# A change to a kernel

A Trainium2 kernel in raw Bass. Each change is traced through the code before it is run; then its result is given, and at the end why.

## The inputs

From the reference program:

~~~python
D_MODEL = 1024
BATCH = 1
SEQ = 512
DEPTH = 2
DEC_BATCH = 8
DEC_SEQ = 4
PAST_LEN = 4096
PAGE_SIZE = 128
H_A = 4
DK_A = 32
DV_A = 64
GATE_RANK_A = 16
GATE_TAU_A = 16.0
H_B = 4
E_B = 64
DV_B = 64
H_C = 4
DK_C = 128
DV_C = 128
D_MIX = H_A * DV_A + H_B * DV_B + H_C * DV_C
D_FF = 2688
CHUNK = 64
EPS = 1e-6
M_INIT = -1e30
NEG_BIG = -1e30
SPLIT_SIZES = (
    H_A * DK_A, H_A * DK_A, H_A * DV_A, H_A * DV_A, GATE_RANK_A,
    H_B * E_B, H_B * E_B, H_B * DV_B, H_B * DV_B,
    H_C * DK_C, H_C * DK_C, H_C * DV_C, H_C * DV_C, H_C, H_C,
)
D_IN = sum(SPLIT_SIZES)
kernel_name = "hybrid_gla_hgrn2_mlstm_decoder_step"
_drawn_inputs = setup_inputs
def setup_inputs(seed: int = 0) -> dict:
    key = jax.random.key(seed)
    ks = jax.random.split(key, 24)
    f32 = jnp.float32
    nrm = lambda k, shape, scale: scale * jax.random.normal(k, shape, f32)
    return {
        'x_prompt': nrm(ks[0], (BATCH, SEQ, D_MODEL), 1.0),
        'x_sample': nrm(ks[1], (DEC_BATCH, DEC_SEQ, D_MODEL), 1.0),
        'state_gla': nrm(ks[2], (DEPTH, DEC_BATCH, H_A, DK_A, DV_A), 1.0),
        'state_hgrn': nrm(ks[3], (DEPTH, DEC_BATCH, H_B, E_B, DV_B), 1.0),
        'state_mlstm_C': nrm(ks[4], (DEPTH, DEC_BATCH, H_C, DK_C, DV_C), 0.5),
        'state_mlstm_n': nrm(ks[5], (DEPTH, DEC_BATCH, H_C, DK_C), 0.5),
        'state_mlstm_m': 1.0 + nrm(ks[6], (DEPTH, DEC_BATCH, H_C), 0.5),
        'norm_gains': 1.0 + nrm(ks[7], (DEPTH, 6, D_MODEL), 0.05),
        'ffn1_w_gate': nrm(ks[8], (DEPTH, D_MODEL, D_FF), D_MODEL ** -0.5),
        'ffn1_w_up': nrm(ks[9], (DEPTH, D_MODEL, D_FF), D_MODEL ** -0.5),
        'ffn1_w_down': nrm(ks[10], (DEPTH, D_FF, D_MODEL), D_FF ** -0.5),
        'w_in': nrm(ks[11], (DEPTH, D_MODEL, D_IN), D_MODEL ** -0.5),
        'gla_w_lr': nrm(ks[12], (DEPTH, GATE_RANK_A, H_A * DK_A), GATE_RANK_A ** -0.5),
        'gla_b_lr': nrm(ks[13], (DEPTH, H_A * DK_A), 0.1),
        'gla_norm': 1.0 + nrm(ks[14], (DEPTH, DV_A), 0.05),
        'hgrn_lb_logits': nrm(ks[15], (DEPTH, H_B * E_B), 1.0),
        'hgrn_norm': 1.0 + nrm(ks[16], (DEPTH, DV_B), 0.05),
        'mlstm_i_bias': nrm(ks[17], (DEPTH, H_C), 0.1),
        'mlstm_f_bias': jnp.linspace(3.0, 6.0, H_C, dtype=f32)[None, :] + nrm(ks[18], (DEPTH, H_C), 0.1),
        'mlstm_norm': 1.0 + nrm(ks[19], (DEPTH, DV_C), 0.05),
        'w_out': nrm(ks[20], (DEPTH, D_MIX, D_MODEL), D_MIX ** -0.5),
        'ffn2_w_gate': nrm(ks[21], (DEPTH, D_MODEL, D_FF), D_MODEL ** -0.5),
        'ffn2_w_up': nrm(ks[22], (DEPTH, D_MODEL, D_FF), D_MODEL ** -0.5),
        'ffn2_w_down': nrm(ks[23], (DEPTH, D_FF, D_MODEL), D_FF ** -0.5),
    }
def setup_inputs(seed=0):
    import zlib
    import numpy as np
    out = dict(_drawn_inputs(seed))
    spreads = {}
    factors = {}
    for name, (base, spread) in spreads.items():
        noise = np.random.default_rng([zlib.crc32(name.encode()), seed]).standard_normal(out[name].shape)
        drawn = base * np.exp(spread * noise) if base else spread * noise
        out[name] = jnp.asarray(drawn.astype(out[name].dtype))
    for name, factor in factors.items():
        out[name] = (out[name] * factor).astype(out[name].dtype)
    return out
~~~

## The kernel

This version passes the check below. Parts that the changes do not touch are left out, as marked.

~~~python
from contextlib import ExitStack
import numpy as np
import concourse.bass as bass
from concourse import mybir
F32 = mybir.dt.float32
F32R = mybir.dt.float32r
U8 = mybir.dt.uint8
ALU = mybir.AluOpType
ACT = mybir.ActivationFunctionType
P = 128
NEG = -1e30
def program(nc, I, O):
    DEPTH, D, FF = I["ffn1_w_gate"].shape
    SEQ = I["x_prompt"].shape[1]
    NB, DS, _ = I["x_sample"].shape
    HA, DKA, DVA = I["state_gla"].shape[2:]
    HB, DKB, DVB = I["state_hgrn"].shape[2:]
    HC, DKC, DVC = I["state_mlstm_C"].shape[2:]
    RANK = I["gla_w_lr"].shape[1]
    NS = NB * DS
    T = SEQ + NS
    HT = T // 2
    DC = D // P
    FC = FF // P
    NCH = SEQ // P
# ... lines 26 to 30 left out
    CQ, CK, CV, CO = 14, 18, 22, 26
    NPROJ = 30
    LR_COL = AG * P + HA * DVA
    IF_COL = NPROJ * P + RANK
    RING, RAW, LEAD = 6, 3, 4
# ... lines 36 to 48 left out
    SCORE = [("diag", 0), ("diag_s", 0)]
    for r, h in enumerate(LEVELS):
        SCORE.append(("level", r))
        if 2 * h <= DS:
# ... lines 53 to 60 stand in the diff
        def at(name, shape, dtype, offset):
            return nc.alloc_sbuf_tensor_at(name, shape, dtype, offset=offset)
        def nbytes(shape, dtype):
            n = int(np.prod(shape[1:])) * (1 if dtype == U8 else 4)
            return (n + 31) // 32 * 32
        def new(name, shape, dtype=F32):
            off = top[0]
            top[0] += nbytes(shape, dtype)
            return at(name, shape, dtype, off)
        def sub(cursor, name, shape, dtype=F32):
            off = cursor[0]
            cursor[0] += nbytes(shape, dtype)
            assert cursor[0] <= cursor[1], name
            return at(name, shape, dtype, off)
        x = new("x", [P, DC, T])
        xn_at = top[0]
        xn_hi = new("xn_hi", [P, DC, T], F32R)
        xn_lo = new("xn_lo", [P, DC, T], F32R)
        xn_end = top[0]
        y_ffn = at("y_ffn", [P, DC, T], F32, xn_at)
        h_at = top[0]
        h_hi = new("h_hi", [P, FC, T], F32R)
        h_lo = new("h_lo", [P, FC, T], F32R)
        h_end = top[0]
# ... lines 85 to 88 left out
        gs = new("gs", [P, 3, T])
        acc = new("acc", [P, T])
        std = new("std", [P, T])
        rstd = new("rstd", [P, T])
        tmp_end = top[0]
        c1 = [h_at, h_end]
        proj = sub(c1, "proj", [P, NPROJ, T])
        qk_l = sub(c1, "qk_l", [P, 2, 2, T])
        ex_l = sub(c1, "ex_l", [P, 2, T])
        q_st = sub(c1, "q_st", [P, T])
        k_st = sub(c1, "k_st", [P, T])
# ... lines 100 to 105 stand in the diff
        par_raw = at("par_raw", [DEPTH * NPAR, P], F32, h_at + nbytes([P, NCH + 1, D], F32))
        tok_out = at("tok_out", [P, NCH + 1, D], F32, h_at)
        c2 = [xn_at, xn_end]
        scores = sub(c2, "scores", [P, 4, NCH * P])
        scores_s = sub(c2, "scores_s", [NS, 4, NS])
# ... lines 111 to 121 stand in the diff
        c3 = [tmp_at, tmp_end]
        row_g = sub(c3, "row_g", [HC, T])
        row_f = sub(c3, "row_f", [HC, T])
        row_m = sub(c3, "row_m", [HC, T])
        row_a = sub(c3, "row_a", [HC, T])
# ... lines 127 to 133 stand in the diff
        causal = new("causal", [P, P])
        causal_s = new("causal_s", [NS, NS])
        bmask = new("bmask", [NS, NB])
# ... lines 137 to 143 left out
        par = new("par", [P, NPAR])
        nrow = new("nrow", [NS + HC, P])
        n_s = new("n_s", [P, NS])
# ... lines 147 to 154 left out
        eps_t = new("eps_t", [P, 1])
# ... lines 156 to 163 left out
        ps = ctx.enter_context(nc.psum_tensor("ps", [P, 8, 512], F32))
        BLR_ROW, GN_ROW = 6 * DC, 6 * DC + 1
        sems = []
        def sem(name):
            s = ctx.enter_context(nc.semaphore(name))
            sems.append(s)
            return s
# ... lines 171 to 234 left out
        round_done = sem("round_done")
        round_read = sem("round_read")
        vexp_ready = sem("vexp_ready")
# ... lines 238 to 244 stand in the diff
        ms_arrived = sem("ms_arrived")
        c_val = sem("c_val")
# ... lines 247 to 253 stand in the diff
        state_stored = sem("state_stored")
        o_squared = sem("o_squared")
        o_ssq = sem("o_ssq")
        o_std = sem("o_std")
        o_norm = sem("o_norm")
        o_ln = sem("o_ln")
        o_gated = sem("o_gated")
        m_hi_ready = sem("m_hi_ready")
        m_ready = sem("m_ready")
        loop_sems = sems[first:]
        def pair(p):
            return ps[:, 2 * p:2 * p + 2, 0:HT]
        def halves(ap):
            return ap.rearrange("p (a n) -> p a n", a=2)
# ... lines 268 to 284 left out
        with nc.Block() as block:
# ... lines 286 to 412 left out
            def _(act):
                act.wait_ge(lb_step, 2 * DEPTH)
# ... lines 415 to 421 stand in the diff
            return AQ if ct == 0 else BQ + ct - 1
        def k_tile(ct):
# ... lines 424 to 430 left out
        def layer(l, block):
            @block.sync
            def _(sp):
# ... lines 434 to 469 left out
                for t0, count, shift in proj_groups():
# ... lines 471 to 474 left out
                    for s0, w0, nn in ((0, LR_COL, RANK), (32, IF_COL, HC), (64, IF_COL + HC, HC)):
                        sp.dma_start(small_raw[:, :, s0:s0 + nn],
                                     I["w_in"][bass.ds(l, 1), :, w0:w0 + nn].rearrange("a (c p) n -> p (a c) n", p=P)
                                     ).then_inc(small_arrived, 16)
                def load_out(q):
# ... lines 480 to 486 stand in the diff
                        sp.dma_start(O["gla_p"][bass.ds(l, 1)].rearrange("a b h k v -> (a b h k) v"),
                                     lin_st[:, 0, NCH - 1, :]).then_inc(state_stored, 16)
                        sp.dma_start(O["gla_s"][bass.ds(l, 1)].rearrange("a b h k v -> (h k) (a b) v"),
                                     s_lin[:, 0]).then_inc(state_stored, 16)
                    else:
                        h2 = slice(2 * ct - 2, 2 * ct)
                        sp.dma_start(O["hgrn_p"][bass.ds(l, 1), :, h2].rearrange("a b h k v -> (a b h k) v"),
                                     lin_st[:, ct, NCH - 1, :]).then_inc(state_stored, 16)
# ... lines 495 to 511 stand in the diff
                sp.dma_start(O["m_s"][bass.ds(l, 1)].rearrange("a b h -> h (a b)"), m_new[:],
                             allow_slow_non_contiguous=True).then_inc(state_stored, 16)
                sp.dma_start(O["m_p"][bass.ds(l, 1)].rearrange("a b h -> h (a b)"), m_ch[:, NCH:NCH + 1],
                             allow_slow_non_contiguous=True).then_inc(state_stored, 16)
                for q in range(LEAD + RAW, 2 * DC):
                    load_out(q)
# ... lines 518 to 524 stand in the diff
                def split(n, q, size):
                    m = size * P
                    pool.wait_ge(w_hi_ready, n + 1)
                    pool.tensor_tensor(w_lo[:, q % RING, 0:m], w_raw[:, q % RAW, 0:m],
                                       w_hi[:, q % RING, 0:m].bitcast(F32), ALU.subtract).then_inc(w_split, 1)
# ... lines 530 to 550 left out
                pool.tensor_tensor(small_lo[:], small_raw[:], small_hi[:].bitcast(F32), ALU.subtract).then_inc(small_split, 1)
                vi = 0
                for ct in range(NCT):
                    pool.wait_ge(round_read, ct * LIN + len(SCORE) + 1)
                    for hh, _, vt, c0 in heads(ct):
                        if vi >= 2:
                            pool.wait_ge(vexp_used, vi - 1)
                        half = v_exp[:, 512 * (vi % 2):512 * (vi % 2) + 512]
                        pool.tensor_tensor(half.rearrange("p (b v) -> p b v", v=DVA),
# ... lines 560 to 576 stand in the diff
                split_tiles(B_DN2, DC, 2, DOWN_BLOCKS, down_size, last=True)
                update_x(2, y_ffn, 2)
            @block.tensor
            def _(pe):
                pe.sem_inc(w_used, RING)
                def product(n, q, size, chunk0, chunks, dst, hi, lo, ready=None):
                    pe.wait_ge(w_split, n + 1 + RAW)
                    for c in range(size(q)):
# ... lines 585 to 588 left out
                        for a, w, z in ((0, w_hi, hi), (1, w_hi, hi), (0, w_hi, lo), (1, w_hi, lo), (0, w_lo, hi), (1, w_lo, hi)):
                            mm = pe.matmul(dst[:, a, :], w[:, q % RING, ws], z[:, k, a * HT:a * HT + HT],
# ... lines 591 to 593 left out
                def pre_sum(norm):
                    pe.wait_ge(x_summed, (DC - 1) * (norm + 1))
                    for a in range(2):
                        mm = pe.matmul(pair(3)[:, a, :], ones[:], acc[:, a * HT:a * HT + HT], start=True, stop=True)
# ... lines 598 to 665 left out
                def begin(k):
                    if k == 1:
                        pe.wait_ge(cols_kept, 3)
                    if k >= 2:
                        pe.wait_ge(round_read, k - 1)
                    return 4 * (k % 2)
                for ct in range(NCT):
# ... lines 673 to 701 left out
                    for hh, rows_, vt, c0 in heads(ct):
                        for c in range(NCH):
                            mm = pe.matmul(ps[rows_, b0, c * 64:c * 64 + 64], k_tok[:, c * P + rows_.start:c * P + rows_.stop],
# ... lines 705 to 708 left out
                    for hh, rows_, vt, c0 in heads(ct):
                        for c in range(NCH):
                            cs = slice(c * P, c * P + P)
                            dst = ps[c0:c0 + 64, b0 + hh, cs]
                            mm = pe.matmul(dst, v_tok[:, vt, c * P + c0:c * P + c0 + 64], scores[:, hh, cs],
                                           start=True, stop=(c == 0))
                            if c:
                                mm = pe.matmul(dst, lin_st[rows_, ct, c - 1, :], q_st[rows_, cs], start=False, stop=True)
                    mm.then_inc(round_done, 1)
# ... lines 718 to 722 left out
                    for hh, rows_, vt, c0 in heads(ct):
                        for b in range(NB):
                            mm = pe.matmul(ps[c0:c0 + 64, b0 + hh, b * DS:b * DS + DS], s_lin[rows_, ct, b, :],
                                           q_st[rows_, SEQ + b * DS:SEQ + b * DS + DS], start=True, stop=True)
                    mm.then_inc(round_done, 1)
                    b0 = begin(k0 + 4)
# ... lines 729 to 746 stand in the diff
                        pe.matmul(ps[:, b0, cs], k[:, cs], q[:, cs], start=True, stop=True)
                        pe.transpose(ps[:, b0 + 2, cs], k[:, cs], ident[:])
                        pe.transpose(ps[:, b0 + 3, cs], v[:, cs], ident[:])
# ... lines 750 to 765 stand in the diff
                        if c:
                            pe.matmul(ps[:, b0, cs], c_st[:, c - 1, :], q[:, cs], start=False, stop=True)
# ... lines 768 to 796 stand in the diff
                    for b in range(2):
                        product(B_OUT + 2 * t + b, B_OUT + 2 * j + b, four, 4 * b, DC, pair(j), xn_hi, xn_lo,
                                lambda k: pe.wait_ge(m_ready, k + 1))
# ... lines 800 to 806 left out
            def _(act):
# ... lines 808 to 886 left out
                for j in range(2):
                    act.activation(qk_l[:, j, 0, :], proj[:, BF + j, :], ACT.Ln, bias=1.0, scale=-1.0).then_inc(logf_ready, 1)
                act.wait_ge(cols_turned, 1)
                act.activation(wcol[:, 0:NCH * HC], ps[:, 6, 64:64 + NCH * HC], ACT.Exp).then_inc(cols_kept, 1)
                act.activation(wcol[0:NS, NCH * HC:], ps[0:NS, 6, 64 + NCH * HC:64 + (NCH + 1) * HC], ACT.Exp).then_inc(cols_kept, 1)
                for ct in range(NCT):
                    sc = 1.0 / TAU if ct == 0 else 1.0
                    for r, h in enumerate(LEVELS):
# ... lines 895 to 897 left out
                        act.activation(ex_l[:, g % 2, 0:end], ex_l[:, g % 2, 0:end], ACT.Exp, scale=sc).then_inc(expo_val, 1)
                        if r == 1:
# ... lines 900 to 910 stand in the diff
                    act.activation(enm[:, SEQ:T], ps[:, b0 + 3, 2 * NS:3 * NS], ACT.Exp, scale=-1.0).then_inc(c_val, 1)
                    act.wait_ge(round_read, k0 + 1)
                    act.wait_ge(wcol_ready, 1)
                    for c in range(NCH):
                        cs = slice(c * P, c * P + P)
# ... lines 916 to 949 stand in the diff
                tiles(act, DC, 3, out_tile)
# ... lines 951 to 956 left out
            def _(dve):
                dve.sem_inc(gate_scaled, 1)
                dve.sem_inc(up_read, 2)
                dve.sem_inc(h_ready, 3)
# ... lines 961 to 1068 left out
                def seqs(row, first=0, count=DS):
                    return row.rearrange("p (b n) -> p b n", n=DS)[:, :, first:first + count]
# ... lines 1071 to 1116 left out
                def choose(ct, i):
# ... lines 1118 to 1123 left out
                    for hh, _, _, _ in heads(ct):
                        if kind == "diag":
                            ins = dve.tensor_tensor(scores[:, hh, :].rearrange("p (c n) -> p c n", n=P),
                                                    ps[:, b0 + hh, :].rearrange("p (c n) -> p c n", n=P),
                                                    ident[:].unsqueeze(1).broadcast_to([P, NCH, P]), ALU.mult)
                        elif kind == "diag_s":
                            ins = dve.tensor_tensor(scores_s[:, hh, :], ps[0:NS, b0 + hh, 0:NS], ident[0:NS, 0:NS], ALU.mult)
# ... lines 1131 to 1143 left out
                for ct in range(NCT):
# ... lines 1145 to 1157 left out
                    for r in range(NL):
# ... lines 1159 to 1162 left out
                        if r == NL - 1:
                            dve.wait_ge(st_val, ct + 1)
                            dve.tensor_tensor(q_st[:], proj[:, q_tile(ct), :], e_st[:], ALU.mult)
                            dve.tensor_tensor(k_st[:], proj[:, k_tile(ct), :], k_st[:], ALU.mult).then_inc(st_scaled, 1)
# ... lines 1167 to 1170 left out
                            i += 1
                    k0 = ct * LIN + len(SCORE)
# ... lines 1173 to 1179 stand in the diff
                    ins.then_inc(round_read, 1)
                    b0 = 4 * ((k0 + 1) % 2)
                    dve.wait_ge(round_done, k0 + 2)
                    for c in range(NCH):
                        own = ps[:, b0, c * 64:c * 64 + 64]
# ... lines 1185 to 1189 left out
                    dve.sem_inc(round_read, 1)
# ... lines 1191 to 1201 left out
                    for hh, _, vt, c0 in heads(ct):
                        o = proj[c0:c0 + 64, v_tiles(ct)[vt], SEQ:T]
                        ins = dve.tensor_tensor(o, o, ps[c0:c0 + 64, b0 + hh, 0:NS], ALU.add)
                    ins.then_inc(round_read, 1)
# ... lines 1206 to 1208 left out
                    dve.wait_ge(round_done, k0 + 5)
                    dve.tensor_tensor(s_lin[:, ct], s_lin[:, ct], ps[:, b0, :].rearrange("p (b v) -> p b v", v=DVA),
                                      ALU.add).then_inc(round_read, 1)
                cn = [0]
                def cstep(ins):
# ... lines 1214 to 1222 stand in the diff
                                             causal[:].unsqueeze(1).broadcast_to([P, NCH, P]), ALU.mult, ALU.add)
# ... lines 1224 to 1243 stand in the diff
                        wo = wprev[:, c * P + P - 1:c * P + P]
                        if c == 0:
                            dve.tensor_copy(c_st[:, 0, :], own)
                            cstep(dve.tensor_copy(n_ch[:, 0:1], nown))
                        else:
                            dve.tensor_scalar(dmat[:, c * P:c * P + P], q[:, c * P:c * P + P], n_ch[:, c - 1:c], None, ALU.mult)
# ... lines 1250 to 1298 stand in the diff
                scale_y(1, y_mix)
                sum_x(2)
                ffn(1, B_UP2, B_DN2)
                rms_inverse(6)
                for c in range(DC + 1):
# ... lines 1304 to 1306 left out
                    if c and c % 2 == 0:
                        dve.wait_ge(y_scaled, 2 * DC + c)
                        dve.tensor_tensor(x[:, c - 1, :], x[:, c - 1, :], y_ffn[:, c - 1, :], ALU.add).then_inc(x_updated, 1)
# ... lines 1310 to 1314 left out
        with nc.Block() as block:
            @block.tensor
            def _(pe):
                for j in range(NCH + 1):
# ... lines 1319 to 1321 left out
                    for c in range(DC):
                        mm = pe.transpose(ps[0:w, 2 * (j % 4) + c // 4, (c % 4) * P:(c % 4) * P + P],
# ... lines 1324 to 1342 left out
def kernel(**inputs):
# ... lines 1344 to 1347 left out
    ins = {name: nc.dram_tensor("in_" + name, a.shape, F32, kind="ExternalInput").ap() for name, a in arrays.items()}
# ... lines 1349 to 1351 left out
        kind, group = name.rsplit("_", 1)
# ... lines 1353 to 1362 left out
~~~

## The check

Each version is built for the chip and then run in the instruction-level simulator with its race detector on. The run must end, and the outputs must be finite and agree with the reference within bounds. A version can fail by a data race, a semaphore race, a deadlock, NaN or inf, wrong values, a read of memory that it has not written, or a refusal by the build. The simulator fills memory that was never written with NaN and refuses most reads of bytes that still belong to an earlier tile. The race detector takes semaphore waits and drains, with what follows from them, as order. Queue order serves between TensorE's matmuls and transposes, except in the row-tile case below; on another engine it does not order a compute instruction's write after an earlier compute instruction's read, whatever the distance. It also counts as data races, when nothing orders them, two engines on one PSUM bank and 32-partition quadrant, reads included; two matmuls from different row tiles of one tiling mode into one bank and quadrant; and two Pool instructions in which different Q7 cores both read or both write the same 16 partitions, the cores being counted from each operand's start partition. A wait on an engine's compute instruction covers its earlier compute instructions. Most reads of SBUF or PSUM bytes last written under another tensor's name are refused, padding included.

## Change 1, to the kernel above

~~~diff
--- before.py
+++ after.py
@@ -53,8 +53,15 @@
             SCORE.append(("level_s", r))
     LIN = len(SCORE) + 5
     NCT = 3
-    CROUNDS = 5
-    NROUND = NCT * LIN + CROUNDS * HC
+    SEQUENCE = [("spread", 0), ("norm", 0), ("qk", 0), ("norm", 1)]
+    for h in range(HC):
+        more = h + 1 < HC
+        SEQUENCE += [("own", h), ("spread", h + 1) if more else ("norm", 2), ("out", h)]
+        SEQUENCE += [("qk", h + 1)] * more + [("samples", h)]
+    SEQUENCE.append(("norm", 3))
+    NROUND = NCT * LIN + len(SEQUENCE)
+    def place(kind, n):
+        return NCT * LIN + SEQUENCE.index((kind, n))
     with ExitStack() as ctx:
         top = [16512]
         NPAR = 6 * DC + 1 + 3
@@ -100,6 +107,11 @@
         e_st = sub(c1, "e_st", [P, T])
         bcum = sub(c1, "bcum", [P, NCT, T])
         small_raw = at("small_raw", [P, DC, 68], F32, c1[1] - nbytes([P, NCT, T], F32))
+        c4 = [h_at + nbytes([P, NPROJ, T], F32), h_end]
+        head_std = sub(c4, "head_std", [P, 4, T])
+        head_sq = sub(c4, "head_sq", [P, 3, T])
+        mix2 = [sub(c4, name, [P, T]) for name in ("dmat2", "wprev2", "enm2")]
+        s_c2 = sub(c4, "s_c2", [P, NB, DVC])
         y_mix = at("y_mix", [P, DC, T], F32, h_at)
         x_sq = at("x_sq", [P, DC, T], F32, h_at + nbytes([P, DC, T], F32))
         tok_in = at("tok_in", [P, NCH + 1, D], F32, h_at)
@@ -111,11 +123,10 @@
         v_tok = sub(c2, "v_tok", [P, 2, NCH * P])
         v_tok_s = sub(c2, "v_tok_s", [NS, 2, P])
         k_tok = sub(c2, "k_tok", [P, NCH * P])
-        k_tok_s = sub(c2, "k_tok_s", [NS, P])
+        k_tok_s = sub(c2, "k_tok_s", [NS, 2, P])
         v_exp = sub(c2, "v_exp", [NS, NB * P])
-        dmat = sub(c2, "dmat", [P, T])
-        wprev = sub(c2, "wprev", [P, T])
-        enm = sub(c2, "enm", [P, T])
+        mix1 = [sub(c2, name, [P, T]) for name in ("dmat1", "wprev1", "enm1")]
+        dmats, wprevs, enms = zip(mix1, mix2)
         c_st = sub(c2, "c_st", [P, NCH, P])
         lin_st = sub(c2, "lin_st", [P, NCT, NCH, DVA])
         pmat = scores
@@ -127,7 +138,7 @@
         row_mt = sub(c3, "row_mt", [HC, T])
         row_w = sub(c3, "row_w", [HC, T])
         s_lin = new("s_lin", [P, NCT, NB, DVA])
-        s_c = new("s_c", [P, NB, DVC])
+        s_cs = [new("s_c1", [P, NB, DVC]), s_c2]
         ident = new("ident", [P, P])
         ones = new("ones", [P, P])
         blk = new("blk", [P, P])
@@ -238,7 +249,7 @@
         vexp_used = sem("vexp_used")
         st_step = sem("st_step")
         slin_arrived = sem("slin_arrived")
-        sc_arrived = sem("sc_arrived")
+        sc_arrived = [sem("sc_arrived0"), sem("sc_arrived1")]
         n_arrived = sem("n_arrived")
         n_turned = sem("n_turned")
         n_kept = sem("n_kept")
@@ -247,7 +258,8 @@
         d_ready = sem("d_ready")
         tok_ready = sem("tok_ready")
         c_step = sem("c_step")
-        c_stored = sem("c_stored")
+        cp_stored = sem("cp_stored")
+        cs_stored = sem("cs_stored")
         den_abs = sem("den_abs")
         n_out_turned = sem("n_out_turned")
         n_out_kept = sem("n_out_kept")
@@ -415,7 +427,6 @@
                 for l in range(DEPTH):
                     act.activation(lb_e[:, l, :], lb_e[:, l, :], ACT.Exp).then_inc(lb_step, 1)
         KS = float(DKC) ** -0.5
-        KC0 = NCT * LIN
         O_TILES = [AV, AV + 1, BI, BI + 1, CV, CV + 1, CV + 2, CV + 3]
         GATE_TILES = [AG, AG + 1, BG, BG + 1, CO, CO + 1, CO + 2, CO + 3]
         def q_tile(ct):
@@ -480,7 +491,9 @@
                     load(B_OUT + q, B_OUT + q, four, rows(I["w_out"], 4 * (q % 2), 4 * (q % 2) + 4, (q // 2) * P))
                 for q in range(LEAD + RAW):
                     load_out(q)
-                cst = I["state_mlstm_C"]
+                def load_c(h):
+                    sp.dma_start(s_cs[h % 2][:], I["state_mlstm_C"][bass.ds(l, 1), :, h].rearrange("a b k v -> k (a b) v")
+                                 ).then_inc(sc_arrived[h % 2], 16)
                 for ct in range(NCT):
                     sp.wait_ge(round_read, (ct + 1) * LIN)
                     if ct == 0:
@@ -495,17 +508,18 @@
                         sp.dma_start(O["hgrn_s"][bass.ds(l, 1), :, h2].rearrange("a b h k v -> (h k) (a b) v"),
                                      s_lin[:, ct]).then_inc(state_stored, 16)
                     if ct == 0:
-                        sp.dma_start(s_c[:], cst[bass.ds(l, 1), :, 0].rearrange("a b k v -> k (a b) v")).then_inc(sc_arrived, 16)
+                        load_c(0)
+                load_c(1)
                 for h in range(HC):
-                    k0 = KC0 + h * CROUNDS
-                    if h:
-                        sp.wait_ge(c_stored, 32 * h)
-                        sp.dma_start(s_c[:], cst[bass.ds(l, 1), :, h].rearrange("a b k v -> k (a b) v")).then_inc(sc_arrived, 16)
-                    sp.wait_ge(round_read, k0 + 3)
+                    sp.wait_ge(round_read, place("own", h) + 1)
                     sp.dma_start(O["c_p"][bass.ds(l, 1), 0, h].rearrange("a k v -> (a k) v"),
-                                 c_st[:, NCH - 1, :]).then_inc(c_stored, 16)
-                    sp.wait_ge(round_read, k0 + 5)
-                    sp.dma_start(O["c_s"][bass.ds(l, 1), :, h].rearrange("a b k v -> k (a b) v"), s_c[:]).then_inc(c_stored, 16)
+                                 c_st[:, NCH - 1, :]).then_inc(cp_stored, 16)
+                    sp.wait_ge(round_read, place("samples", h) + 1)
+                    sp.dma_start(O["c_s"][bass.ds(l, 1), :, h].rearrange("a b k v -> k (a b) v"), s_cs[h % 2][:]
+                                 ).then_inc(cs_stored, 16)
+                    if h + 2 < HC:
+                        sp.wait_ge(cs_stored, 16 * (h + 1))
+                        load_c(h + 2)
                 sp.wait_ge(n_out_kept, 1)
                 sp.dma_start(O["n_s"][bass.ds(l, 1)].rearrange("a b h k -> (a b h) k"), nrow[0:NS, :]).then_inc(state_stored, 16)
                 sp.dma_start(O["n_p"][bass.ds(l, 1)].rearrange("a b h k -> (a b h) k"), nrow[NS:NS + HC, :]).then_inc(state_stored, 16)
@@ -518,7 +532,8 @@
                 load_up(B_UP2, I["ffn2_w_gate"], I["ffn2_w_up"])
                 load_down(B_DN2, I["ffn2_w_down"])
                 sp.wait_ge(state_stored, 16 * 10)
-                sp.wait_ge(c_stored, 32 * HC)
+                sp.wait_ge(cp_stored, 16 * HC)
+                sp.wait_ge(cs_stored, 16 * HC)
             @block.gpsimd
             def _(pool):
                 pool.sem_inc(w_split, RAW)
@@ -560,17 +575,21 @@
                                            v_tok_s[:, vt, c0:c0 + DVA].unsqueeze(1).broadcast_to([NS, NB, DVA]),
                                            bmask[:].unsqueeze(2).broadcast_to([NS, NB, DVA]), ALU.mult).then_inc(vexp_ready, 1)
                         vi += 1
+                def gated(j):
+                    o = proj[:, O_TILES[j], :]
+                    pool.wait_ge(o_squared, j + 1)
+                    pool.tensor_tensor(o, o, proj[:, GATE_TILES[j], :], ALU.mult).then_inc(o_gated, 1)
+                for j in range(4):
+                    gated(j)
                 for h in range(HC):
                     pool.wait_ge(tok_ready, h + 1)
                     pool.wait_ge(vexp_used, vi)
                     pool.tensor_tensor(v_exp[:].rearrange("p (b v) -> p b v", v=DVC),
-                                       v_tok_s[:, 0, :].unsqueeze(1).broadcast_to([NS, NB, DVC]),
+                                       v_tok_s[:, h % 2, :].unsqueeze(1).broadcast_to([NS, NB, DVC]),
                                        bmask[:].unsqueeze(2).broadcast_to([NS, NB, DVC]), ALU.mult).then_inc(vexp_ready, 1)
                     vi += 1
-                for j in range(DC):
-                    o = proj[:, O_TILES[j], :]
-                    pool.wait_ge(o_squared, j + 1)
-                    pool.tensor_tensor(o, o, proj[:, GATE_TILES[j], :], ALU.mult).then_inc(o_gated, 1)
+                for j in range(4, DC):
+                    gated(j)
                 split_tiles(B_OUT, DC, 3, 2, four)
                 update_x(1, y_mix)
                 split_tiles(B_UP2, FC, 3, 4, four)
@@ -729,18 +748,16 @@
                     for hh, rows_, vt, c0 in heads(ct):
                         vi = (0, 4, 6)[ct] + hh
                         pe.wait_ge(vexp_ready, vi + 1)
-                        pe.matmul(ps[rows_, b0, :], k_tok_s[:, rows_], v_exp[:, 512 * (vi % 2):512 * (vi % 2) + 512],
+                        pe.matmul(ps[rows_, b0, :], k_tok_s[:, 0, rows_], v_exp[:, 512 * (vi % 2):512 * (vi % 2) + 512],
                                   start=True, stop=True).then_inc(vexp_used, 1)
                     pe.wait_ge(vexp_used, (4, 6, 8)[ct])
                     pe.sem_inc(round_done, 1)
-                for h in range(HC):
-                    k0 = KC0 + h * CROUNDS
-                    b0 = begin(k0)
+                def spread(h, b0):
                     for n, row in enumerate((row_m, row_a, row_mt)):
                         pe.matmul(ps[:, b0 + n, 0:SEQ], sel[:, h, :], row[:, 0:SEQ], start=True, stop=True)
                         mm = pe.matmul(ps[:, b0 + 3, n * NS:n * NS + NS], sel[:, h, :], row[:, SEQ:T], start=True, stop=True)
                     mm.then_inc(round_done, 1)
-                    b0 = begin(k0 + 1)
+                def qk(h, b0):
                     q, k, v = proj[:, CQ + h, :], proj[:, CK + h, :], proj[:, CV + h, :]
                     for c in range(NCH):
                         cs = slice(c * P, c * P + P)
@@ -750,16 +767,16 @@
                     pe.matmul(ps[0:NS, b0 + 1, 0:NS], k[:, SEQ:T], q[:, SEQ:T], start=True, stop=True)
                     pe.transpose(ps[0:NS, b0 + 1, 64:64 + P], k[:, SEQ:T], ident[:])
                     pe.transpose(ps[0:NS, b0 + 1, 192:192 + P], v[:, SEQ:T], ident[:]).then_inc(round_done, 1)
-                    b0 = begin(k0 + 2)
-                    pe.wait_ge(round_read, k0 + 2)
+                def own(h, b0):
+                    pe.wait_ge(round_read, place("qk", h) + 1)
                     for c in range(NCH):
                         cs = slice(c * P, c * P + P)
                         pe.matmul(ps[:, b0, cs], k_tok[:, cs], v_tok[:, 0, cs], start=True, stop=True)
                         mm = pe.matmul(ps[:, b0 + 1, c:c + 1], k_tok[:, cs], ones[:, 0:1], start=True, stop=True)
                     mm.then_inc(round_done, 1)
-                    b0 = begin(k0 + 3)
-                    pe.wait_ge(round_read, k0 + 3)
-                    pe.wait_ge(sc_arrived, 16 * (h + 1))
+                def out(h, b0):
+                    q, dmat, s_c = proj[:, CQ + h, :], dmats[h % 2], s_cs[h % 2]
+                    pe.wait_ge(round_read, place("own", h) + 1)
                     for c in range(NCH):
                         cs = slice(c * P, c * P + P)
                         pe.matmul(ps[:, b0, cs], v_tok[:, 0, cs], pmat[:, 0, cs], start=True, stop=(c == 0))
@@ -768,29 +785,34 @@
                         pe.matmul(ps[:, b0 + 1, cs], ones[:], pmat[:, 0, cs], start=True, stop=(c == 0))
                         if c:
                             pe.matmul(ps[:, b0 + 1, cs], ones[:], dmat[:, cs], start=False, stop=True)
-                    pe.matmul(ps[:, b0 + 2, 0:NS], v_tok_s[:, 0, :], scores_s[:, 0, :], start=True, stop=True)
+                    pe.matmul(ps[:, b0 + 2, 0:NS], v_tok_s[:, h % 2, :], scores_s[:, 0, :], start=True, stop=True)
+                    pe.wait_ge(sc_arrived[h % 2], 16 * (h // 2 + 1))
                     for b in range(NB):
                         pe.matmul(ps[:, b0 + 2, 64 + b * DS:64 + b * DS + DS], s_c[:, b, :],
                                   q[:, SEQ + b * DS:SEQ + b * DS + DS], start=True, stop=True)
                     pe.matmul(ps[:, b0 + 3, 0:NS], ones[0:NS, :], scores_s[:, 0, :], start=True, stop=False)
                     pe.matmul(ps[:, b0 + 3, 0:NS], ones[:], dmat[:, SEQ:T], start=False, stop=True).then_inc(round_done, 1)
-                    b0 = begin(k0 + 4)
+                def samples(h, b0):
                     pe.wait_ge(vexp_ready, 8 + h + 1)
                     for a in range(2):
-                        pe.matmul(ps[:, b0 + a, :], k_tok_s[:], v_exp[:, a * 512:a * 512 + 512], start=True, stop=True)
-                    pe.matmul(ps[:, b0 + 2, 0:NB], k_tok_s[:], bmask[:], start=True, stop=True).then_inc(vexp_used, 1)
+                        pe.matmul(ps[:, b0 + a, :], k_tok_s[:, h % 2, :], v_exp[:, a * 512:a * 512 + 512], start=True, stop=True)
+                    pe.matmul(ps[:, b0 + 2, 0:NB], k_tok_s[:, h % 2, :], bmask[:], start=True, stop=True).then_inc(vexp_used, 1)
                     pe.wait_ge(vexp_used, 8 + h + 1)
                     pe.sem_inc(round_done, 1)
+                def norm(n, b0):
+                    for j in (2 * n, 2 * n + 1):
+                        pe.wait_ge(o_squared, j + 1)
+                        for a in range(2):
+                            mm = pe.matmul(ps[:, b0 + 2 * (j % 2) + a, 0:HT], blk[:] if j < 4 else ones[:],
+                                           head_sq[:, j % 3, a * HT:a * HT + HT], start=True, stop=True)
+                        mm.then_inc(o_ssq, 1)
+                    pe.wait_ge(o_ssq, 2 * n + 2)
+                    pe.sem_inc(round_done, 1)
+                program_of = {"spread": spread, "qk": qk, "own": own, "out": out, "samples": samples, "norm": norm}
+                for kind, n in SEQUENCE:
+                    program_of[kind](n, begin(place(kind, n)))
                 pe.wait_ge(round_read, NROUND)
                 pe.transpose(ps[0:NS + HC, 7, 0:P], n_all[:], ident[:]).then_inc(n_out_turned, 1)
-                for j in range(DC):
-                    pe.wait_ge(o_squared, j + 1)
-                    if j >= 3:
-                        pe.wait_ge(o_ln, j - 2)
-                    for a in range(2):
-                        mm = pe.matmul(pair(j % 3)[:, a, :], blk[:] if j < 4 else ones[:], gs[:, j % 3, a * HT:a * HT + HT],
-                                       start=True, stop=True)
-                    mm.then_inc(o_ssq, 1)
                 pe.wait_ge(o_ln, DC)
                 def out_tile(t, j, i):
                     pe.wait_ge(y_copied, DC + t + 1)
@@ -900,11 +922,15 @@
                             act.wait_ge(st_arg, ct + 1)
                             act.activation(e_st[:], bcum[:, ct, :], ACT.Exp, scale=sc)
                             act.activation(k_st[:], k_st[:], ACT.Exp, scale=sc).then_inc(st_val, 1)
-                for h in range(HC):
-                    k0 = KC0 + h * CROUNDS
+                def weights(h):
+                    k0 = place("spread", h)
                     b0 = 4 * (k0 % 2)
+                    dmat, wprev, enm = dmats[h % 2], wprevs[h % 2], enms[h % 2]
                     act.wait_ge(round_done, k0 + 1)
-                    act.wait_ge(round_read, k0)
+                    if h >= 2:
+                        act.wait_ge(round_read, place("samples", h - 2) + 1)
+                    else:
+                        act.wait_ge(round_read, NCT * LIN)
                     act.activation(wprev[:, 0:SEQ], ps[:, b0 + 1, 0:SEQ], ACT.Exp)
                     act.activation(wprev[:, SEQ:T], ps[:, b0 + 3, NS:2 * NS], ACT.Exp)
                     act.activation(enm[:, 0:SEQ], ps[:, b0 + 2, 0:SEQ], ACT.Exp, scale=-1.0)
@@ -916,34 +942,61 @@
                         act.activation(dmat[:, cs], dmat[:, cs], ACT.Exp, bias=gcol[:, c * HC + h:c * HC + h + 1])
                     act.activation(dmat[0:NS, SEQ:T], dmat[0:NS, SEQ:T], ACT.Exp,
                                    bias=gcol[0:NS, NCH * HC + h:NCH * HC + h + 1]).then_inc(d_ready, 1)
-                    b0 = 4 * ((k0 + 1) % 2)
-                    act.wait_ge(round_done, k0 + 2)
+                def tokens(h):
+                    k0 = place("qk", h)
+                    b0 = 4 * (k0 % 2)
+                    act.wait_ge(round_done, k0 + 1)
                     for c in range(NCH):
                         cs = slice(c * P, c * P + P)
                         act.activation(k_tok[:, cs], ps[:, b0 + 2, cs], ACT.Copy, scale=wcol[:, c * HC + h:c * HC + h + 1])
-                    act.activation(k_tok_s[:], ps[0:NS, b0 + 1, 64:64 + P], ACT.Copy,
+                    act.activation(k_tok_s[:, h % 2, :], ps[0:NS, b0 + 1, 64:64 + P], ACT.Copy,
                                    scale=wcol[0:NS, NCH * HC + h:NCH * HC + h + 1])
                     act.activation(v_tok[:, 0, :], ps[:, b0 + 3, :], ACT.Copy)
-                    act.activation(v_tok_s[:, 0, :], ps[0:NS, b0 + 1, 192:192 + P], ACT.Copy).then_inc(tok_ready, 1)
-                    b0 = 4 * ((k0 + 3) % 2)
-                    act.wait_ge(round_done, k0 + 4)
-                    act.activation(dmat[:, 0:SEQ], ps[:, b0 + 1, :], ACT.Abs)
-                    act.activation(dmat[:, SEQ:T], ps[:, b0 + 3, 0:NS], ACT.Abs).then_inc(den_abs, 1)
-                act.wait_ge(c_stored, 32 * HC)
+                    act.activation(v_tok_s[:, h % 2, :], ps[0:NS, b0 + 1, 192:192 + P], ACT.Copy).then_inc(tok_ready, 1)
+                def denominator(h):
+                    k0 = place("out", h)
+                    b0 = 4 * (k0 % 2)
+                    act.wait_ge(round_done, k0 + 1)
+                    act.activation(dmats[h % 2][:, 0:SEQ], ps[:, b0 + 1, :], ACT.Abs)
+                    act.activation(dmats[h % 2][:, SEQ:T], ps[:, b0 + 3, 0:NS], ACT.Abs).then_inc(den_abs, 1)
+                def head_logs(n):
+                    b0 = 4 * (place("norm", n) % 2)
+                    for j in (2 * n, 2 * n + 1):
+                        act.wait_ge(o_ssq, j + 1)
+                        if j >= 4:
+                            act.wait_ge(o_norm, j - 3)
+                        act.activation(halves(head_std[:, j % 4, :]), ps[:, b0 + 2 * (j % 2):b0 + 2 * (j % 2) + 2, 0:HT],
+                                       ACT.Ln, bias=eps_t[:, 0:1], scale=1.0 / (DVA if j < 4 else DVC)).then_inc(o_ln, 1)
+                def head_roots(j0):
+                    for j in range(j0, j0 + 4):
+                        act.wait_ge(o_ln, j + 1)
+                        act.activation(head_std[:, j % 4, :], head_std[:, j % 4, :], ACT.Exp, scale=-0.5).then_inc(o_std, 1)
+                def mixed_high(j):
+                    act.wait_ge(o_norm, j + 1)
+                    act.activation(xn_hi[:, j, :], proj[:, O_TILES[j], :], ACT.Copy).then_inc(m_hi_ready, 1)
+                weights(0)
+                head_logs(0)
+                tokens(0)
+                head_logs(1)
+                head_roots(0)
+                for h in range(HC):
+                    if h + 1 < HC:
+                        weights(h + 1)
+                        denominator(h)
+                        tokens(h + 1)
+                    else:
+                        head_logs(2)
+                        denominator(h)
+                act.wait_ge(round_done, place("samples", HC - 1) + 1)
+                act.wait_ge(cp_stored, 16 * HC)
                 act.wait_ge(state_stored, 16 * 6)
-                for j in range(DC + 1):
-                    if j < DC:
-                        st = (acc, std, rstd)[j % 3]
-                        act.wait_ge(o_ssq, j + 1)
-                        if j >= 3:
-                            act.wait_ge(o_norm, j - 2)
-                        act.activation(halves(st[:]), pair(j % 3), ACT.Ln, bias=eps_t[:, 0:1],
-                                       scale=1.0 / (DVA if j < 4 else DVC)).then_inc(o_ln, 1)
-                        act.wait_ge(o_ln, j + 1)
-                        act.activation(st[:], st[:], ACT.Exp, scale=-0.5).then_inc(o_std, 1)
-                    if j:
-                        act.wait_ge(o_norm, j)
-                        act.activation(xn_hi[:, j - 1, :], proj[:, O_TILES[j - 1], :], ACT.Copy).then_inc(m_hi_ready, 1)
+                for j in range(4):
+                    mixed_high(j)
+                head_logs(3)
+                head_roots(4)
+                for j in range(4, DC):
+                    mixed_high(j)
+                act.wait_ge(cs_stored, 16 * HC)
                 def out_tile(t, j, i):
                     high_next(B_OUT, 2, 3, t, j, i, (0, 1), four)
                     y_square(DC, y_mix, t, j)
@@ -1173,7 +1226,7 @@
                     b0 = 4 * (k0 % 2)
                     dve.wait_ge(round_done, k0 + 1)
                     dve.tensor_copy(k_tok[:], ps[:, b0, :])
-                    dve.tensor_copy(k_tok_s[:], ps[0:NS, b0 + 1, 0:P])
+                    dve.tensor_copy(k_tok_s[:, 0, :], ps[0:NS, b0 + 1, 0:P])
                     for m in range(len(v_tiles(ct))):
                         dve.tensor_copy(v_tok[:, m, :], ps[:, b0 + 2 + m, :])
                         ins = dve.tensor_copy(v_tok_s[:, m, :], ps[0:NS, b0 + 1, P + m * P:2 * P + m * P])
@@ -1214,9 +1267,9 @@
                     ins.then_inc(c_step, 1)
                     cn[0] += 1
                     dve.wait_ge(c_step, cn[0])
-                for h in range(HC):
-                    k0 = KC0 + h * CROUNDS
-                    b0 = 4 * (k0 % 2)
+                def mask(h):
+                    b0 = 4 * (place("spread", h) % 2)
+                    dmat = dmats[h % 2]
                     dve.wait_ge(c_val, h + 1)
                     dve.scalar_tensor_tensor(dmat[:, 0:SEQ].rearrange("p (c n) -> p c n", n=P),
                                              ps[:, b0, :].rearrange("p (c n) -> p c n", n=P), -1.0,
@@ -1224,20 +1277,27 @@
                     cstep(dve.scalar_tensor_tensor(dmat[0:NS, SEQ:T], ps[0:NS, b0 + 3, 0:NS], -1.0, causal_s[:],
                                                    ALU.mult, ALU.add))
                     dve.sem_inc(round_read, 1)
-                    b0 = 4 * ((k0 + 1) % 2)
-                    dve.wait_ge(round_done, k0 + 2)
+                def weighted(h):
+                    k0 = place("qk", h)
+                    b0 = 4 * (k0 % 2)
+                    q, dmat = proj[:, CQ + h, :], dmats[h % 2]
+                    dve.wait_ge(round_done, k0 + 1)
                     dve.wait_ge(d_ready, h + 1)
                     dve.scalar_tensor_tensor(pmat[:, 0, :], ps[:, b0, :], KS, dmat[:, 0:SEQ], ALU.mult, ALU.mult)
                     dve.wait_ge(tok_ready, h + 1)
                     dve.scalar_tensor_tensor(scores_s[:, 0, :], ps[0:NS, b0 + 1, 0:NS], KS, dmat[0:NS, SEQ:T],
                                              ALU.mult, ALU.mult)
-                    cstep(dve.tensor_tensor(proj[:, CQ + h, :], proj[:, CQ + h, :], wprev[:], ALU.mult))
+                    cstep(dve.tensor_tensor(q, q, wprevs[h % 2][:], ALU.mult))
                     dve.sem_inc(round_read, 1)
-                    b0 = 4 * ((k0 + 2) % 2)
-                    dve.wait_ge(round_done, k0 + 3)
+                def normaliser(h):
+                    return n_s[:].rearrange("p (b h) -> p b h", h=HC)[:, :, h:h + 1]
+                def carry(h):
+                    k0 = place("own", h)
+                    b0 = 4 * (k0 % 2)
+                    q, dmat, wprev = proj[:, CQ + h, :], dmats[h % 2], wprevs[h % 2]
+                    dve.wait_ge(round_done, k0 + 1)
                     if h:
-                        dve.wait_ge(c_stored, 32 * h)
-                    q = proj[:, CQ + h, :]
+                        dve.wait_ge(cp_stored, 16 * h)
                     for c in range(NCH):
                         own = ps[:, b0, c * P:c * P + P]
                         nown = ps[:, b0 + 1, c:c + 1]
@@ -1250,49 +1310,84 @@
                             dve.scalar_tensor_tensor(c_st[:, c, :], c_st[:, c - 1, :], wo, own, ALU.mult, ALU.add)
                             cstep(dve.scalar_tensor_tensor(n_ch[:, c:c + 1], n_ch[:, c - 1:c], wo, nown, ALU.mult, ALU.add))
                     dve.tensor_copy(n_all[:, NS + h:NS + h + 1], n_ch[:, NCH - 1:NCH])
-                    nb = n_s[:].rearrange("p (b h) -> p b h", h=HC)[:, :, h:h + 1]
-                    cstep(dve.tensor_tensor(seqs(dmat[:, SEQ:T]), seqs(q[:, SEQ:T]), nb.broadcast_to([P, NB, DS]), ALU.mult))
+                    cstep(dve.tensor_tensor(seqs(dmat[:, SEQ:T]), seqs(q[:, SEQ:T]),
+                                            normaliser(h).broadcast_to([P, NB, DS]), ALU.mult))
                     dve.sem_inc(round_read, 1)
-                    b0 = 4 * ((k0 + 3) % 2)
+                def quotient(h):
+                    b0 = 4 * (place("out", h) % 2)
+                    dmat = dmats[h % 2]
                     dve.wait_ge(den_abs, h + 1)
-                    cstep(dve.tensor_tensor(dmat[:], dmat[:], enm[:], ALU.max))
+                    cstep(dve.tensor_tensor(dmat[:], dmat[:], enms[h % 2][:], ALU.max))
                     cstep(dve.reciprocal(dmat[:], dmat[:]))
                     dve.tensor_tensor(proj[:, CV + h, 0:SEQ], ps[:, b0, :], dmat[:, 0:SEQ], ALU.mult)
                     os = proj[:, CV + h, SEQ:T]
                     cstep(dve.tensor_copy(os, ps[:, b0 + 2, 0:NS]))
                     cstep(dve.tensor_tensor(os, os, ps[:, b0 + 2, 64:64 + NS], ALU.add))
-                    dve.tensor_tensor(os, os, dmat[:, SEQ:T], ALU.mult).then_inc(round_read, 1)
-                    b0 = 4 * ((k0 + 4) % 2)
-                    wo = seqs(wprev[:, SEQ:T], DS - 1, 1)
+                    cstep(dve.tensor_tensor(os, os, dmat[:, SEQ:T], ALU.mult))
+                    dve.sem_inc(round_read, 1)
+                def sample_states(h):
+                    k0 = place("samples", h)
+                    b0 = 4 * (k0 % 2)
+                    s_c = s_cs[h % 2]
+                    wo = seqs(wprevs[h % 2][:, SEQ:T], DS - 1, 1)
                     na = n_all[:, 0:NS].rearrange("p (b h) -> p b h", h=HC)[:, :, h:h + 1]
                     dve.tensor_tensor(s_c[:], s_c[:], wo.broadcast_to([P, NB, DVC]), ALU.mult)
-                    cstep(dve.tensor_tensor(na, nb, wo, ALU.mult))
-                    dve.wait_ge(round_done, k0 + 5)
+                    cstep(dve.tensor_tensor(na, normaliser(h), wo, ALU.mult))
+                    dve.wait_ge(round_done, k0 + 1)
                     for a in range(2):
                         half = s_c[:, a * NB // 2:(a + 1) * NB // 2, :]
                         dve.tensor_tensor(half, half, ps[:, b0 + a, :].rearrange("p (b v) -> p b v", v=DVC), ALU.add)
                     dve.tensor_tensor(na, na, ps[:, b0 + 2, 0:NB].unsqueeze(2), ALU.add).then_inc(round_read, 1)
+                def head_square(j):
+                    o = proj[:, O_TILES[j], :]
+                    if j >= 3:
+                        dve.wait_ge(o_ssq, j - 2)
+                    dve.tensor_tensor(head_sq[:, j % 3, :], o, o, ALU.mult).then_inc(o_squared, 1)
+                def logs_read(n):
+                    dve.wait_ge(o_ln, 2 * n + 2)
+                    dve.sem_inc(round_read, 1)
+                def head_norm(j):
+                    o = proj[:, O_TILES[j], :]
+                    g = GN_ROW + (0 if j < 2 else 1 if j < 4 else 2)
+                    dve.wait_ge(o_std, j + 1)
+                    dve.wait_ge(o_gated, j + 1)
+                    dve.scalar_tensor_tensor(o, o, par[:, g:g + 1], head_std[:, j % 4, :], ALU.mult, ALU.mult).then_inc(o_norm, 1)
+                def mixed_low(j):
+                    dve.wait_ge(m_hi_ready, j + 1)
+                    dve.tensor_tensor(xn_lo[:, j, :], proj[:, O_TILES[j], :], xn_hi[:, j, :].bitcast(F32), ALU.subtract
+                                      ).then_inc(m_ready, 1)
+                dve.wait_ge(round_read, NCT * LIN)
+                for j in range(3):
+                    head_square(j)
+                mask(0)
+                head_square(3)
+                logs_read(0)
+                weighted(0)
+                logs_read(1)
+                for h in range(HC):
+                    carry(h)
+                    if h + 1 < HC:
+                        mask(h + 1)
+                    else:
+                        logs_read(2)
+                    if h == 0:
+                        for j in range(4):
+                            head_norm(j)
+                    quotient(h)
+                    if h + 1 < HC:
+                        weighted(h + 1)
+                    head_square(4 + h)
+                    sample_states(h)
+                for j in range(4):
+                    mixed_low(j)
+                logs_read(3)
                 dve.wait_ge(n_out_turned, 1)
                 dve.tensor_copy(nrow[:], ps[0:NS + HC, 7, 0:P]).then_inc(n_out_kept, 1)
-                for j in range(DC + 3):
-                    if j < DC:
-                        o = proj[:, O_TILES[j], :]
-                        if j >= 3:
-                            dve.wait_ge(o_ssq, j - 2)
-                        dve.tensor_tensor(gs[:, j % 3, :], o, o, ALU.mult).then_inc(o_squared, 1)
-                    if 2 <= j < DC + 2:
-                        m = j - 2
-                        o, st = proj[:, O_TILES[m], :], (acc, std, rstd)[m % 3]
-                        gcolumn = GN_ROW + (0 if m < 2 else 1 if m < 4 else 2)
-                        dve.wait_ge(o_std, m + 1)
-                        dve.wait_ge(o_gated, m + 1)
-                        dve.scalar_tensor_tensor(o, o, par[:, gcolumn:gcolumn + 1], st[:], ALU.mult, ALU.mult).then_inc(o_norm, 1)
-                    if j >= 3:
-                        m = j - 3
-                        dve.wait_ge(o_norm, m + 1)
-                        dve.wait_ge(m_hi_ready, m + 1)
-                        dve.tensor_tensor(xn_lo[:, m, :], proj[:, O_TILES[m], :], xn_hi[:, m, :].bitcast(F32), ALU.subtract
-                                          ).then_inc(m_ready, 1)
+                for j in range(4, DC):
+                    head_norm(j)
+                    if j > 4:
+                        mixed_low(j - 1)
+                mixed_low(DC - 1)
                 clear_acc(2)
                 tiles(dve, DC, 3, keep_y(DC, y_mix, B_OUT, 2))
                 rms_inverse(4)
~~~

### Trace

1. Hunks in order.
   - SEQUENCE and place() replace fixed rounds.
   - head_std, head_sq, mix2 and s_c2 go into the h region. k_tok_s gains a half, and dmat, wprev, enm become pairs.
   - s_c becomes s_cs. sc_arrived becomes two semaphores, and c_stored splits into cp_stored and cs_stored.
   - SP gets load_c. Pool gates tiles 0-3 before the heads.
   - PE, ACT and DVE are cut into round functions, and norm rounds replace the old tail loop on gs/acc/std/rstd.

2. Sizes. T=544, so one tile is 2176 bytes.
   - c4 starts at 65280: head_std 8704, head_sq 6528, mix2 6528, s_c2 4096, ending at 91136. The h region is 2·21·2176=91392, so it fits.
   - c2: 8192+512+4096+1024+2048+1024+4096+6528+2048+3072=32640, against 34816.
   - `zip(mix1, mix2)` gives three pairs.

3. Sequence, with K=NCT·LIN: 0 spread0, 1 norm0, 2 qk0, 3 norm1, 4 own0, 5 spread1, 6 out0, 7 qk1, 8 samples0, 9 own1, 10 spread2, 11 out1, 12 qk2, 13 samples1, 14 own2, 15 spread3, 16 out2, 17 qk3, 18 samples2, 19 own3, 20 norm2, 21 out3, 22 samples3, 23 norm3. DVE's increments run mask0, logs0, weighted0, logs1, carry0, mask1, quotient0, weighted1, samples0, and so on to carry3, logs2, quotient3, samples3, logs3. The orders agree, 24 each.

4. Does the start deadlock? PE norm0 needs o_squared 2, and DVE squares tiles 0-2 before mask(0). head_square(3) waits o_ssq 1, which norm0 supplies without needing mask(0). qk0 waits round_read K+1 (mask0). norm1 waits K+2 and o_squared 4. ACT's order weights0, logs0, tokens0, logs1, roots matches, so it proceeds.

5. Middle trip, h=1. ACT weights(2) waits samples0 read (K+9), and PE begin(10) also needs K+9. DVE carry(1) waits cp_stored 16, and SP issued that store after own0, before its samples0 wait. load_c(2) follows cs_stored 16, and out2 waits sc_arrived[0] at 32. One load per semaphore is in flight. cp_stored has one store in flight at a time, since carry(h) waits the previous one.

6. Last trip. norm2 needs o_squared 6, given in h=1. head_logs(2) needs o_norm 1 and 2, given in h=0. head_square(7) waits o_ssq 5, from norm2. DVE then waits m_hi_ready 1..4, and ACT gives them after round_done of samples3, cp_stored 64 and state_stored 96. SP can issue all of those. head_logs(3) and logs_read(3) follow. No cycle.

7. Could state_stored 96 be met by the later n_s store? That store needs n_out_kept, which DVE gives after mixed_low(3), itself after ACT's wait. Closed by DVE's order.

8. PSUM. A norm round writes b0+2·(j%2)+a, and `dve.wait_ge(o_ln, 2 * n + 2)` precedes the release. In qk, DVE touches bank b0+1 only after tok_ready, while ACT reads b0+1..b0+3. out is released after den_abs. Begin waits for round k-2. The transpose into bank 7 waits NROUND, after norm3 (odd round, banks 4-7) is read.

9. Overlays. head_sq covers ex_l and q_st, mix2 covers k_st, e_st and bcum[0], and s_c2 covers bcum[1..2]. The first writes follow round_read K: the DVE wait, ACT's `round_read, NCT * LIN` and SP's last ct wait. The deepest readers of those buffers are partly in omitted lines. head_std is first written by Ln. dmat2 columns SEQ:T are written on all rows by carry before PE reads them.

10. Double halves. tokens(2) rewrites half 0 of k_tok_s and v_tok_s after qk2 (12), past samples0 (8) on PE. v_tok and pmat are rewritten after out(h), through ACT's round_done wait and den_abs. wprev, enm and dmat of parity h are rewritten after samples(h-2) is read.

11. xn_hi and xn_lo over c2: the last PE reads are covered by samples3's round_done, c_st by cp_stored, lin_st by state_stored. DVE's own reads of wprev1 predate round_read values that PE waited on. The split final multiply in quotient now goes through cstep, so head_square(4+h) reads finished data.

12. Increments on round_read. In the `SEQUENCE` rounds most come from `dve.sem_inc(round_read, 1)` after a cstep, but sample_states ends with `.then_inc(round_read, 1)` on an engine instruction. The Trainium skill's PSUM page says an increment on a trailing sequencer instruction can fire while earlier engine work is in flight. After samples0..2, carry(h+1) runs csteps before its sem_inc, which orders the pair. Is the same true after samples3?

13. After sample_states(3), DVE issues mixed_low(0..3), then logs_read(3): wait o_ln 8, sem_inc. Trace o_ln 8: ACT head_logs(3) waits o_ssq 8, from PE norm3, whose begin waits round_read K+22, i.e. through quotient3. o_squared 8 precedes sample_states(3). ACT's waits before it are round_done of samples3, cp_stored and state_stored, and o_norm up to 4. m_hi_ready comes from ACT. None of these waits for the last three additions of sample_states(3), and no one here waits on m_ready before o_ln 8.

14. Who waits there? SP: `sp.wait_ge(round_read, place("samples", h) + 1)` with h=3 is K+23. The value K+22 is quotient3's. Either the `na` addition or logs_read(3)'s sem_inc can raise it to K+23. Met by the latter, SP would store s_c2 while DVE may still add into it. PE's NROUND wait, K+24, needs both increments and is sound. The removed tail had no round_read increment after the last head.

15. Counterweight: the norm3 path takes far longer than three DVE additions, so values come out right. A detector that lets a queue's later sem_inc cover earlier instructions on the same engine would see nothing.

16. Weighing: banks, space, overlays and progress close. The one open place is the final pair of round_read increments, unordered by any wait, against SP's K+23. The forecast is a semaphore race there, with a pass the close alternative.

Verdict before the run: it fails with a semaphore race (chance of passing: 48 in 100).

### Result

The version failed with a semaphore race.

~~~text
SemaphoreRace: DVE (I-7535) increments semaphore 166:round_read from 71 to 72 and is not ordered after SP (I-977)'s wait for it >= 71, which can be met by DVE (I-7525) (incremented it to 71) and also by this update: on hardware the wait may pass after either.
~~~

## Trying a fix

Step 14 found it. SP's wait for 71 is the one for `place("samples", 3) + 1`, I-7525 is the increment on the last `na` addition, and I-7535 is the `sem_inc` of `logs_read(3)`, to 72. DVE must see 71 before issuing the latter.

~~~diff
--- before.py
+++ after.py
@@ -1346,4 +1346,5 @@
                 def logs_read(n):
                     dve.wait_ge(o_ln, 2 * n + 2)
+                    dve.wait_ge(round_read, place("norm", n))
                     dve.sem_inc(round_read, 1)
                 def head_norm(j):
~~~

The new wait for 71 needs the last addition's increment, so the `sem_inc` to 72 follows what SP's wait counted. In `logs_read(0)` to `logs_read(2)` the waits are for 49, 51 and 68, all supplied by DVE's own earlier increments, so no cycle arises. No count or space total changes. The remaining risk is another fault hidden by this one, likely in the overlays whose readers stand in left-out lines. Chance of passing: 85 in 100.

The patched version passed the check.

The pass confirms that ordering the last `na` addition before the final `sem_inc` cures the race; the patched version was not run on a chip. "DVE must see 71" is too narrow: the `sem_inc` to 72 must come after the addition's completion or after SP's wait for 71. A `cstep` round that addition, with a `sem_inc` after it, would give the first. In `logs_read(0)` to `logs_read(2)` the new wait adds no needed order. The change stays whole. The forecast's doubt about overlays guessed at left-out lines.

## Why change 1 failed

The deciding rule is the check's: a wait for a count races with an increment that can also meet it, in place of one that it counted, and that is ordered neither after the wait nor after the increments that it counted. The Trainium skill's PSUM page supports it, since a sequencer increment can fire while engine work is in flight.

Before the change, the tail raised `round_read` no more after the last head's attached increment, and after the earlier heads a later `c_step` wait came first.

A chip is exposed: SP could store `s_cs[1]` before its additions end (not run).

The trace in hindsight. The forecast was right, and by the real cause. Steps 12 to 14 decided it, and they hold: the attached increment, the missing cover through `o_ln` 8, and SP's wait at K+23.

Step 15 rested on a guess about time: "takes far longer than three DVE additions". `norm` 3 needs `o_squared` 8 and `round_read` 70, both possible before the additions of `sample_states(3)`, so no printed wait puts it after them.

The result settles step 15's doubt: the detector does not let a later `sem_inc` cover earlier engine instructions that the engine has not waited for or drained. The patched version's pass closes, for the check, step 9's doubt over readers in left-out lines.

To carry over. When a change adds a sequencer-only `sem_inc` to a semaphore that an earlier instruction on the same engine raises on completion, look for a wait that counts on the earlier increment. Where the new one can meet that wait in place of the earlier one, it must be ordered after that completion or after that wait. Check above all the last trip, where the next trip's waits are missing.
